# MoE layers: transposed router logits, shortened routing arithmetic, and new PSUM banks and waits for the second expert down product

A Trainium2 kernel in raw Bass, reviewed for correctness before it was run.

## The reference

~~~python
import jax, jax.numpy as jnp
from jax import lax
import numpy as np
D_MODEL = 1024
BATCH = 1
SEQ = 256
DEPTH = 2
CHUNK = 64
LOOKBACK_CHUNKS = 8
BAND = (LOOKBACK_CHUNKS + 1) * CHUNK
N_MIXERS = 2
N_HEADS = 16
HEAD_DIM = D_MODEL // N_HEADS
MAX_REL = 128
N_REL = 2 * MAX_REL + 1
SSM_GROUP = 16
SSM_GROUPS = D_MODEL // SSM_GROUP
SSM_STATE = 64
DT_MIN = 1e-3
DT_MAX = 1e-1
N_EXPERT_GROUPS = 4
EXPERTS_PER_GROUP = 8
N_EXPERTS = N_EXPERT_GROUPS * EXPERTS_PER_GROUP
TOP_K = 2
D_EXPERT = D_MODEL // 4
RMS_EPS = 1e-6
NEG_BIG = -1e30
kernel_name = "interleaved_chunkattn_s5_hiermoe"
def rms_norm(x, g):
    x32 = x.astype(jnp.float32)
    y = x32 * lax.rsqrt(jnp.mean(x32 * x32, axis=-1, keepdims=True) + RMS_EPS)
    return (y * g.astype(jnp.float32)).astype(x.dtype)
def chunked_rel_attention(h, w_qkv, w_o, rel_bias):
    b, s, _ = h.shape
    nc = s // CHUNK
    q, k, v = jnp.split(h @ w_qkv, 3, axis=-1)
    q = q.reshape(b, nc, CHUNK, N_HEADS, HEAD_DIM)
    pad = ((0, 0), (LOOKBACK_CHUNKS * CHUNK, 0), (0, 0))
    def gather_band(t):
        t = jnp.pad(t, pad).reshape(b, nc + LOOKBACK_CHUNKS, CHUNK, N_HEADS, HEAD_DIM)
        return jnp.concatenate([t[:, j:j + nc] for j in range(LOOKBACK_CHUNKS + 1)], axis=2)
    kb, vb = gather_band(k), gather_band(v)
    scores = jnp.einsum('bcqhd,bckhd->bhcqk', q, kb).astype(jnp.float32) * (HEAD_DIM ** -0.5)
    q_pos = LOOKBACK_CHUNKS * CHUNK + jnp.arange(CHUNK)
    dist = q_pos[:, None] - jnp.arange(BAND)[None, :]
    rel_idx = jnp.clip(dist, -MAX_REL, MAX_REL) + MAX_REL
    bias = rel_bias[:, rel_idx].astype(jnp.float32)
    key_chunk = jnp.arange(nc)[:, None] - LOOKBACK_CHUNKS + jnp.arange(BAND)[None, :] // CHUNK
    valid = key_chunk >= 0
    scores = jnp.where(valid[None, None, :, None, :], scores + bias[None, :, None], NEG_BIG)
    p = jax.nn.softmax(scores, axis=-1).astype(vb.dtype)
    o = jnp.einsum('bhcqk,bckhd->bcqhd', p, vb).reshape(b, s, D_MODEL)
    return o @ w_o
def _complex_affine_combine(e1, e2):
    a1r, a1i, b1r, b1i = e1
    a2r, a2i, b2r, b2i = e2
    ar = a2r * a1r - a2i * a1i
    ai = a2r * a1i + a2i * a1r
    br = a2r * b1r - a2i * b1i + b2r
    bi = a2r * b1i + a2i * b1r + b2i
    return (ar, ai, br, bi)
def s5_mixer(h, lambda_re, lambda_im, log_step, b_re, b_im, c_re, c_im, d_skip, w_out):
    bsz, s, _ = h.shape
    h32 = h.astype(jnp.float32)
    u = h32.reshape(bsz, s, SSM_GROUPS, SSM_GROUP)
    lam_re = jnp.minimum(lambda_re.astype(jnp.float32), -1e-4)
    lam_im = lambda_im.astype(jnp.float32)
    step = jnp.exp(log_step.astype(jnp.float32))[:, None]
    decay = jnp.exp(lam_re * step)
    ang = lam_im * step
    abar_re = decay * jnp.cos(ang)
    abar_im = decay * jnp.sin(ang)
    denom = lam_re * lam_re + lam_im * lam_im
    num_re = abar_re - 1.0
    f_re = ((num_re * lam_re + abar_im * lam_im) / denom)[..., None]
    f_im = ((abar_im * lam_re - num_re * lam_im) / denom)[..., None]
    br = b_re.astype(jnp.float32)
    bi = b_im.astype(jnp.float32)
    bbar_re = f_re * br - f_im * bi
    bbar_im = f_re * bi + f_im * br
    bu_re = jnp.einsum('blgc,gpc->blgp', u, bbar_re)
    bu_im = jnp.einsum('blgc,gpc->blgp', u, bbar_im)
    a_re = jnp.broadcast_to(abar_re, bu_re.shape)
    a_im = jnp.broadcast_to(abar_im, bu_im.shape)
    _, _, x_re, x_im = lax.associative_scan(_complex_affine_combine, (a_re, a_im, bu_re, bu_im), axis=1)
    y = (jnp.einsum('blgp,gcp->blgc', x_re, c_re.astype(jnp.float32))
         - jnp.einsum('blgp,gcp->blgc', x_im, c_im.astype(jnp.float32)))
    y = y.reshape(bsz, s, D_MODEL) + d_skip.astype(jnp.float32) * h32
    y = jax.nn.gelu(y).astype(h.dtype)
    a, g = jnp.split(y @ w_out, 2, axis=-1)
    return a * jax.nn.sigmoid(g)
def hierarchical_moe(h, w_group_router, b_group_router, w_expert_router, b_expert_router,
                     w_gate, w_up, w_down):
    bsz, s, d = h.shape
    t = h.reshape(-1, d)
    group_logits = (t @ w_group_router).astype(jnp.float32) + b_group_router.astype(jnp.float32)
    group_prob = jax.nn.softmax(group_logits, axis=-1)
    g_prob, g_idx = lax.top_k(group_prob, 1)
    exp_logits = (jnp.einsum('td,gde->tge', t, w_expert_router).astype(jnp.float32)
                  + b_expert_router.astype(jnp.float32))
    sel_logits = jnp.take_along_axis(exp_logits, g_idx[:, :, None], axis=1)[:, 0]
    top_logits, e_idx = lax.top_k(sel_logits, TOP_K)
    e_w = jax.nn.softmax(top_logits, axis=-1) * g_prob
    global_idx = g_idx * EXPERTS_PER_GROUP + e_idx
    gates = jnp.sum(jax.nn.one_hot(global_idx, N_EXPERTS, dtype=jnp.float32) * e_w[..., None], axis=1)
    out = jnp.zeros(t.shape, jnp.float32)
    for e in range(N_EXPERTS):
        hid = jax.nn.silu(t @ w_gate[e]) * (t @ w_up[e])
        out = out + gates[:, e:e + 1] * (hid @ w_down[e]).astype(jnp.float32)
    return out.astype(h.dtype).reshape(bsz, s, d)
def setup_inputs(seed: int = 0) -> dict:
    key = jax.random.key(seed)
    ks = jax.random.split(key, 24)
    n_attn = (DEPTH + 1) // 2
    n_ssm = DEPTH // 2
    D, F = D_MODEL, D_EXPERT
    nrm = jax.random.normal
    f32 = jnp.float32
    log_step = jax.random.uniform(ks[5], (n_ssm, SSM_GROUPS), f32,
                                  float(np.log(DT_MIN)), float(np.log(DT_MAX)))
    lam_im_base = jnp.pi * jnp.arange(SSM_STATE, dtype=f32)
    return {
        "x": nrm(ks[0], (BATCH, SEQ, D), f32),
        "norm_mix": 1.0 + 0.02 * nrm(ks[1], (DEPTH, D), f32),
        "norm_ffn": 1.0 + 0.02 * nrm(ks[2], (DEPTH, D), f32),
        "norm_final": 1.0 + 0.02 * nrm(ks[3], (D,), f32),
        "attn_w_qkv": nrm(ks[4], (n_attn, D, 3 * D), f32) * D ** -0.5,
        "attn_w_o": nrm(ks[6], (n_attn, D, D), f32) * D ** -0.5,
        "attn_rel_bias": 0.1 * nrm(ks[7], (n_attn, N_HEADS, N_REL), f32),
        "ssm_lambda_re": -0.5 + 0.01 * nrm(ks[8], (n_ssm, SSM_GROUPS, SSM_STATE), f32),
        "ssm_lambda_im": lam_im_base + 0.01 * nrm(ks[9], (n_ssm, SSM_GROUPS, SSM_STATE), f32),
        "ssm_log_step": log_step,
        "ssm_b_re": nrm(ks[10], (n_ssm, SSM_GROUPS, SSM_STATE, SSM_GROUP), f32) * (2 * SSM_GROUP) ** -0.5,
        "ssm_b_im": nrm(ks[11], (n_ssm, SSM_GROUPS, SSM_STATE, SSM_GROUP), f32) * (2 * SSM_GROUP) ** -0.5,
        "ssm_c_re": nrm(ks[12], (n_ssm, SSM_GROUPS, SSM_GROUP, SSM_STATE), f32) * SSM_STATE ** -0.5,
        "ssm_c_im": nrm(ks[13], (n_ssm, SSM_GROUPS, SSM_GROUP, SSM_STATE), f32) * SSM_STATE ** -0.5,
        "ssm_d": nrm(ks[14], (n_ssm, D), f32),
        "ssm_w_out": nrm(ks[15], (n_ssm, D, 2 * D), f32) * D ** -0.5,
        "moe_w_group_router": nrm(ks[16], (DEPTH, D, N_EXPERT_GROUPS), f32) * D ** -0.5,
        "moe_b_group_router": 0.01 * nrm(ks[17], (DEPTH, N_EXPERT_GROUPS), f32),
        "moe_w_expert_router": nrm(ks[18], (DEPTH, N_EXPERT_GROUPS, D, EXPERTS_PER_GROUP), f32) * D ** -0.5,
        "moe_b_expert_router": 0.01 * nrm(ks[19], (DEPTH, N_EXPERT_GROUPS, EXPERTS_PER_GROUP), f32),
        "moe_w_gate": nrm(ks[20], (DEPTH, N_EXPERTS, D, F), f32) * D ** -0.5,
        "moe_w_up": nrm(ks[21], (DEPTH, N_EXPERTS, D, F), f32) * D ** -0.5,
        "moe_w_down": nrm(ks[22], (DEPTH, N_EXPERTS, F, D), f32) * F ** -0.5,
    }
def reference(x, norm_mix, norm_ffn, norm_final, attn_w_qkv, attn_w_o, attn_rel_bias,
              ssm_lambda_re, ssm_lambda_im, ssm_log_step, ssm_b_re, ssm_b_im, ssm_c_re, ssm_c_im,
              ssm_d, ssm_w_out, moe_w_group_router, moe_b_group_router, moe_w_expert_router,
              moe_b_expert_router, moe_w_gate, moe_w_up, moe_w_down):
    h = x
    for i in range(DEPTH):
        j = i // N_MIXERS
        hn = rms_norm(h, norm_mix[i])
        if i % N_MIXERS == 0:
            mix = chunked_rel_attention(hn, attn_w_qkv[j], attn_w_o[j], attn_rel_bias[j])
        else:
            mix = s5_mixer(hn, ssm_lambda_re[j], ssm_lambda_im[j], ssm_log_step[j],
                           ssm_b_re[j], ssm_b_im[j], ssm_c_re[j], ssm_c_im[j],
                           ssm_d[j], ssm_w_out[j])
        h = h + mix
        hn = rms_norm(h, norm_ffn[i])
        h = h + hierarchical_moe(hn, moe_w_group_router[i], moe_b_group_router[i],
                                 moe_w_expert_router[i], moe_b_expert_router[i],
                                 moe_w_gate[i], moe_w_up[i], moe_w_down[i])
    return rms_norm(h, norm_final)
_drawn_inputs = setup_inputs
def setup_inputs(seed=0):
    import zlib
    import numpy as np
    out = dict(_drawn_inputs(seed))
    spreads = {}
    factors = {}
    for name, (base, spread) in spreads.items():
        noise = np.random.default_rng([zlib.crc32(name.encode()), seed]).standard_normal(out[name].shape)
        drawn = base * np.exp(spread * noise) if base else spread * noise
        out[name] = __import__('jax').numpy.asarray(drawn.astype(out[name].dtype))
    for name, factor in factors.items():
        out[name] = (out[name] * factor).astype(out[name].dtype)
    return out
~~~

## The kernel before

This version passed the check below.

Parts that the change does not touch are left out, as marked.

~~~python
from contextlib import ExitStack
import numpy as np
import concourse.bass as bass
from concourse import mybir
F32 = mybir.dt.float32
F32R = mybir.dt.float32r
I32 = mybir.dt.int32
ALU = mybir.AluOpType
ACT = mybir.ActivationFunctionType
AX = mybir.AxisListType
P = 128
D = 1024
T = 256
TT = T // P
KT = D // P
H, HD = 16, 64
HP = H // 2
CH = 64
MAXREL = 128
NREL = 2 * MAXREL + 1
G, GC, NS = 64, 16, 64
ST = G * NS // P
NCH = T // CH
EG, EPG = 4, 8
E = EG * EPG
F = D // 4
FT = F // P
CAP = 64
WINDOWS = T // CAP
QUAD = 4
QS = QUAD * CAP
NQ = E // QUAD
NR = EG + E
EPS = 1e-6
NEG = -1e30
RING = 4
SLOT = 3 * D * F // P
REV = 2 * T - 1 - P
WCOL = D // RING
HPS = WCOL // P
UNITS = 6
GU = 2 * D * F // P
TURNS = (2, 4)
def trunk_program(nc, a, out):
    ctx = ExitStack()
    with ctx:
        base = (nc.sbuf_base + 63) // 64 * 64
        where = [base]
        def fixed(name, shape, dt=F32):
            n = int(np.prod(shape[1:])) * 4
            t = nc.alloc_sbuf_tensor_at(name, shape, dt, offset=where[0])
            where[0] += (n + 63) // 64 * 64
            return t
        def sem(name):
            return ctx.enter_context(nc.semaphore(name))
        ring = fixed("ring", [P, RING, SLOT])
        x = fixed("x", [P, TT, D])
        normw = fixed("normw", [P, D])
        xnT_at = where[0]
        xnT = fixed("xnT", [P, KT, T])
        bT = fixed("bT", [P, 2, KT, P])
        cT = fixed("cT", [P, 2, ST, 2 * GC])
        q4 = fixed("q4", [P, 4 * T])
        par = fixed("par", [P, 5, ST])
        router_w = fixed("router_w", [P, 2, KT, NR])
        router_b = fixed("router_b", [P, 2, NR])
        ident = fixed("ident", [P, P])
        before = fixed("before", [P, P])
        ones = fixed("ones", [P, P])
        slot_iota = fixed("slot_iota", [P, CAP])
        rev_e = fixed("rev_e", [P, E])
        rev_g = fixed("rev_g", [P, EG])
        small = fixed("small", [P, 12, TT])
        lam = fixed("lam", [ST, 2, P])
        logstep = fixed("logstep", [ST, 2])
        dskip = fixed("dskip", [P, KT])
        rank = fixed("rank", [P, TT, E])
        gates = fixed("gates", [P, TT, E])
        route = fixed("route", [P, 6, TT, E])
        glog = fixed("glog", [P, TT, NR])
        sel = fixed("sel", [P, TT, E])
        count_i = fixed("count_i", [P, 2], I32)
        sc = fixed("sc", [P, 14, ST])
        arena = where[0]
        def at(name, shape, off, dt=F32):
            return nc.alloc_sbuf_tensor_at(name, shape, dt, offset=arena + 4 * off)
        qk = at("qk", [P, 2, 4, T], 0)
        v = at("v", [P, 2, TT, WCOL], 2048)
        oT = at("oT", [P, KT, T], 3072)
        bias = at("bias", [P, H, 3 * P], 5120)
# ... lines 91 to 94 left out
        rb_rev = at("rb_rev", [H, REV], 13952)
        xn = at("xn", [P, TT, D], 0)
        xg = at("xg", [P, KT, QS], 0)
        xh = at("xh", [P, TT, D], 2048, F32R)
        xl = at("xl", [P, TT, D], 4096, F32R)
        yh = at("yh", [P, 2, D], 6144, F32R)
        yl = nc.alloc_sbuf_tensor_at("yl", [P, 2, D], F32R, offset=xnT_at)
        pick = at("pick", [P, TT, QUAD, CAP], 10240, F32R)
        pickT = at("pickT", [P, 2, T], 10752, F32R)
        sg = at("sg", [P, 2, F], 11264)
        hid = at("hid", [P, 2, F], 11776)
        hidT = at("hidT", [P, 2, FT, P], 12288)
        gq = at("gq", [P, TT, QUAD], 12800)
        gslot = at("gslot", [P, 2], 12816)
        disc = at("disc", [ST, 12, P], 13856)
        b_blk = at("b_blk", [P, 2, ST, 2 * GC], 8192)
        c_raw = at("c_raw", [P, 2, KT, 2, NS], 8192)
        b_raw = at("b_raw", [P, 2, ST, GC], 12832)
        b_tmp = at("b_tmp", [P, 2, ST, GC], 13856)
        t_tmp = at("t_tmp", [P, ST * CH // 4], 14880)
        cosT = at("cosT", [P, ST, CH], 8192)
        sinT = at("sinT", [P, ST, CH], 12832)
        yT = at("yT", [P, KT, T], 0)
        decayT = at("decayT", [P, ST, CH], 2048)
        zb = at("zb", [P, 2, 2, 4 * T], 4096)
        qb = at("qb", [P, 2, 4 * T], 10240)
        sig = at("sig", [P, 2, WCOL], 14880)
        yb = at("yb", [P, 2, T], 12288)
        assert arena + 4 * 15392 <= nc.sbuf_usable_end, (arena, nc.sbuf_usable_end)
        ps = ctx.enter_context(nc.psum_tensor("ps", [P, 8, 512], F32))
        rev_dram = nc.dram_tensor("rev_bias", (H, REV), F32).ap()
        x_loaded, small_loaded = sem("x_loaded"), sem("small_loaded")
        braw_loaded, craw_loaded = sem("braw_loaded"), sem("craw_loaded")
        rb_loaded, rev_ready, rev_stored, bias_loaded = (sem(n) for n in ("rb_loaded", "rev_ready", "rev_stored", "bias_loaded"))
        normw0_loaded, normw_loaded = sem("normw0_loaded"), sem("normw_loaded")
        const_ready, pool_chain = sem("const_ready"), sem("pool_chain")
        dve_chain = sem("dve_chain")
        slot_full = [sem(f"slot_full{s}") for s in range(RING)]
        down_full = [sem(f"down_full{s}") for s in range(RING)]
        slot_free = [sem(f"slot_free{s}") for s in range(RING)]
        ms_ready, rms_ready, xn_ready = sem("ms_ready"), sem("rms_ready"), sem("xn_ready")
        xh_ready, xl_ready = sem("xh_ready"), sem("xl_ready")
        tr_done, tr_evac = sem("tr_done"), sem("tr_evac")
        qkv_done, qkv_evac = sem("qkv_done"), sem("qkv_evac")
        step_ready, step_exp, ang_ready, ang_sin = (sem(n) for n in ("step_ready", "step_exp", "ang_ready", "ang_sin"))
        par_ready, par_turned, c_turned, b_ready, b_turned, par_evac = (
            sem(n) for n in ("par_ready", "par_turned", "c_turned", "b_ready", "b_turned", "par_evac"))
        den_ready, inv_ready, bT_evac = sem("den_ready"), sem("inv_ready"), sem("bT_evac")
        s_done, nmax_ready, exp_done, p_ready, pt_done, pt_evac_a = (
            sem(n) for n in ("s_done", "nmax_ready", "exp_done", "p_ready", "pt_done", "pt_evac_a"))
        o_done, o_evac = sem("o_done"), sem("o_evac")
        proj_done, proj_added = sem("proj_done"), sem("proj_added")
        logit_done, sel_ready, rank_done = (sem(n) for n in ("logit_done", "sel_ready", "rank_done"))
        glog_ready, gexp_done, e2_ready, e2_done = (sem(n) for n in ("glog_ready", "gexp_done", "e2_ready", "e2_done"))
        count_ready = sem("count_ready")
        bu_done, bu_used, q_ready, q_used, y_done, y_used, gelu_in, gelu_done = (
            sem(n) for n in ("bu_done", "bu_used", "q_ready", "q_used", "y_done", "y_used", "gelu_in", "gelu_done"))
        glu_done, sig_done, glu_added = sem("glu_done"), sem("sig_done"), sem("glu_added")
        out_stored = sem("out_stored")
        q4_ready, z_ready, tables_ready = sem("q4_ready"), sem("z_ready"), sem("tables_ready")
        class MoeSems:
            def __init__(self, tag):
                self.pick_ready = sem(f"pick_ready_{tag}")
# ... lines 158 to 163 left out
                self.silu_done = sem(f"silu_done_{tag}")
                self.hid_ready = sem(f"hid_ready_{tag}")
                self.hT_done = sem(f"hT_done_{tag}")
                self.hT_evac = sem(f"hT_evac_{tag}")
                self.down_done = sem(f"down_done_{tag}")
                self.yh_done = sem(f"yh_done_{tag}")
                self.yl_done = sem(f"yl_done_{tag}")
                self.comb_done = sem(f"comb_done_{tag}")
                self.x_added = sem(f"x_added_{tag}")
# ... lines 173 to 194 left out
        def _(sp):
# ... lines 196 to 243 left out
            def experts(layer):
                S = main[layer]
# ... lines 246 to 257 left out
                R = more[layer]
# ... lines 259 to 284 left out
            for tt in range(TT):
                sp.wait_ge(xn_ready, 2 * 4 + tt + 1)
                sp.dma_start(out[0, tt * P:(tt + 1) * P, :], xn[:, tt, :]).then_inc(out_stored, 16)
            sp.wait_ge(out_stored, 16 * TT)
        @block.gpsimd
        def _(pool):
# ... lines 291 to 295 left out
            G_ = nc.gpsimd
            def discretise():
# ... lines 298 to 309 left out
                MAGIC = float(1.5 * 2 ** 23)
# ... lines 311 to 319 left out
                PI = float(np.nextafter(np.float32(np.pi), np.float32(0)))
                pc(G_.tensor_scalar(d[:, 6, :], ang, -PI, PI, ALU.max, ALU.min))
                pc(G_.tensor_scalar(t2, d[:, 6, :], 0.0, -2.0, ALU.min, ALU.mult))
                pc(G_.tensor_tensor(t1, d[:, 6, :], t2, ALU.add))
                G_.tensor_scalar(d[:, 7, :], t1, -1.0, float(np.pi / 2), ALU.mult, ALU.add).then_inc(ang_ready, 1)
                pool.wait_ge(ang_sin, 1)
                pool.wait_ge(step_exp, 2)
# ... lines 327 to 332 left out
                pc(G_.tensor_tensor(t2, li, li, ALU.mult))
                G_.tensor_tensor(den, t1, t2, ALU.add).then_inc(den_ready, 1)
                pool.wait_ge(inv_ready, 1)
                pc(G_.tensor_tensor(t1, nre, lr, ALU.mult))
# ... lines 337 to 421 left out
            for o in range(KT):
# ... lines 423 to 434 left out
                pc(nc.gpsimd.tensor_tensor(by_tile(q1), zi, si, ALU.mult))
                nc.gpsimd.tensor_tensor(q0, q0, q1, ALU.subtract).then_inc(q_ready, 1)
                pool.wait_ge(q_ready, 2 * o + 1)
                pc(nc.gpsimd.tensor_tensor(by_tile(q1), zi, co, ALU.mult))
                pool.wait_ge(q4_ready, o + 1)
                nc.gpsimd.tensor_tensor(q1, q1, q4[:], ALU.add).then_inc(q_ready, 1)
            pool.wait_ge(bu_used, 2 * KT)
            pool.wait_ge(z_ready, KT)
# ... lines 443 to 445 left out
        def _(act):
# ... lines 447 to 463 left out
            def evac_qkv(u):
# ... lines 465 to 468 left out
                if c < HPS:
                    dst = dst.rearrange("p (t q) -> p t q", t=TT)
                    src = src.rearrange("p (t q) -> p t q", t=TT)[:, :, ::-1]
                nc.scalar.copy(dst, src).then_inc(qkv_evac, 1)
            def exps(hp):
                act.wait_ge(nmax_ready, hp + 1)
# ... lines 475 to 480 left out
            def evac_pT(hp):
                act.wait_ge(pt_done, hp + 1)
                nc.scalar.copy(pT[:], ps[:, 5:7, 0:3 * P]).then_inc(pt_evac_a, 1)
            def evac_o(hp):
                act.wait_ge(o_done, hp + 1)
# ... lines 486 to 489 left out
            for s in range(1, RING + 1):
# ... lines 491 to 498 left out
                if s == 2:
                    act.wait_ge(small_loaded, 16 * 18)
                    act.wait_ge(rev_stored, 16)
                    nc.scalar.activation(disc[:, 0, 0:2], logstep[:], ACT.Exp).then_inc(step_exp, 1)
                if s == 3:
                    act.wait_ge(step_ready, 1)
                    nc.scalar.activation(disc[:, 2, :], disc[:, 1, :], ACT.Exp).then_inc(step_exp, 1)
            act.wait_ge(ang_ready, 1)
            nc.scalar.activation(disc[:, 8:10, :], disc[:, 6:8, :], ACT.Sin).then_inc(ang_sin, 1)
            def take_gathered(S, n, us):
                for u in us:
                    act.wait_ge(S.gath_done, 4 * n + u + 1)
                    nc.scalar.copy(xg[:, 2 * u:2 * u + 2, :], ps[:, u % 2, :].rearrange("p (c s) -> p c s", c=2))\
                      .then_inc(S.xg_evac, 1)
            def take_turned(S, n):
                act.wait_ge(S.turn_done, n + 1)
                nc.scalar.copy(pickT[:], ps[:, 5, :].rearrange("p (r t) -> p r t", r=2)).then_inc(S.pt_evac, 1)
            def moe_act(S, n, last):
                for r in range(2):
                    act.wait_ge(S.gu_done, 2 * n + r + 1)
                    nc.scalar.activation(sg[:, r, :], ps[:, 2 + r, 0:F], ACT.Silu).then_inc(S.silu_done, 1)
                for r in range(2):
                    act.wait_ge(S.hT_done, 2 * n + r + 1)
                    nc.scalar.copy(hidT[:, r], ps[:, 4 + r, 0:F].rearrange("p (j s) -> p j s", j=FT)).then_inc(S.hT_evac, 1)
                    if r == 0 and not last:
                        take_gathered(S, n + 1, (0, 1))
                for r in range(2):
                    act.wait_ge(S.down_done, 2 * n + r + 1)
                    act.wait_ge(S.gslot_ready, 2 * n + 2)
                    nc.scalar.activation(yh[:, r, :].rearrange("p (b n) -> p b n", b=2), ps[:, 6:8, :], ACT.Copy,
                                         scale=gslot[:, r:r + 1]).then_inc(S.yh_done, 1)
                    if r == 0 and not last:
                        take_gathered(S, n + 1, (2, 3))
                act.wait_ge(S.comb_done, 4 * n + 4)
                if not last:
                    take_turned(S, n + 1)
            def moe_start(S, n):
                take_gathered(S, n, range(4))
                take_turned(S, n)
            def layer_moe(layer):
                i = 2 * layer + 1
                norm_root(i)
                turn_evac(i)
                for tt in range(TT):
                    act.wait_ge(xn_ready, 2 * i + tt + 1)
                    nc.scalar.copy(xh[:, tt, :], xn[:, tt, :]).then_inc(xh_ready, 1)
                act.wait_ge(glog_ready, layer + 1)
                nc.scalar.activation(route[:, 0, :, 0:EG], route[:, 1, :, 0:EG], ACT.Exp).then_inc(gexp_done, 1)
                act.wait_ge(e2_ready, layer + 1)
                nc.scalar.activation(small[:, 9, :], small[:, 8, :], ACT.Exp).then_inc(e2_done, 1)
                moe_start(main[layer], 0)
                with act.Fori(0, NQ - 1) as it:
                    moe_act(main[layer], it, False)
                moe_act(main[layer], NQ - 1, True)
                act.wait_ge(count_ready, layer + 1)
                most = act.value_load(count_i[0:1, layer:layer + 1], min_val=0, max_val=T)
                with act.If(most > CAP):
                    with act.Fori(0, WINDOWS - 1) as w:
                        moe_start(more[layer], w * NQ)
# ... lines 558 to 579 left out
        def _(dve):
            lk = Chain(dve, dve_chain)
            V = nc.vector
            def norm(i):
                ss, ms, rt, r0, t0, t1, rs = (small[:, j, :] for j in (0, 1, 2, 3, 4, 5, 6))
                for tt in range(TT):
                    lk(V.tensor_tensor_reduce(out=xn[:, tt, :], in0=x[:, tt, :], in1=x[:, tt, :], scale=1.0, scalar=0.0,
                                              op0=ALU.mult, op1=ALU.add, accum_out=ss[:, tt:tt + 1]))
                V.tensor_scalar(ms, ss, 1.0 / D, EPS, ALU.mult, ALU.add).then_inc(ms_ready, 1)
                dve.wait_ge(rms_ready, i + 1)
                lk(V.reciprocal(r0, rt))
# ... lines 591 to 603 left out
            lk(V.tensor_copy(rb_rev[:, far:], rb_row[:, NREL - 1:0:-1]))
            V.tensor_copy(rb_rev[:, 0:far], rb_row[:, NREL - 1:NREL].to_broadcast([H, far])).then_inc(rev_ready, 1)
            dve.wait_ge(x_loaded, 16)
            norm(0)
# ... lines 608 to 610 left out
            def att_norm(hp):
# ... lines 612 to 614 left out
                for qt, w in ((0, slice(0, P)), (1, slice(P, 3 * P))):
                    n = w.stop - w.start
                    V.tensor_tensor(s_sb[:, b, :, w], s_sb[:, b, :, w],
                                    stat[:, 2, b, :, qt:qt + 1].to_broadcast([P, 2, n]), ALU.mult).then_inc(p_ready, 1)
            def att_max(hp):
                b = hp % 2
# ... lines 621 to 623 left out
                lk(V.scalar_tensor_tensor(out=s_sb[:, b], in0=ps[:, 3:5, 0:3 * P], scalar=HD ** -0.5,
                                          in1=bias[:, 2 * hp:2 * hp + 2, :], op0=ALU.mult, op1=ALU.add))
                lk(V.tensor_reduce(stat[:, 0, b, :, 0:1], s_sb[:, b, :, 0:P], AX.X, ALU.max, negate=True))
                V.tensor_reduce(stat[:, 0, b, :, 1:2], s_sb[:, b, :, P:3 * P], AX.X, ALU.max, negate=True)\
                 .then_inc(nmax_ready, 1)
            for hp in range(0, HP, HPS):
# ... lines 630 to 633 left out
            for u in range(2 * RING):
                s, tt = divmod(u, 2)
                dve.wait_ge(proj_done, u + 1)
                xs = x[:, tt, s * WCOL:(s + 1) * WCOL]
                V.tensor_tensor(xs, xs, ps[:, u % 3, 0:WCOL], ALU.add).then_inc(proj_added, 1)
            dve.wait_ge(proj_added, 2 * RING)
            dve.wait_ge(den_ready, 1)
            V.reciprocal(disc[:, 0, :], disc[:, 5, :]).then_inc(inv_ready, 1)
            def routing(layer):
                def bc(ap, n):
                    return ap.unsqueeze(2).to_broadcast([P, TT, n])
                r0, r1, r2, r3, r4, r5 = (route[:, j] for j in range(6))
                v0, v1, v2, v3 = (small[:, j, :] for j in (7, 8, 9, 10))
                m1 = small[:, 11, :]
                gl, el = glog[:, :, 0:EG], glog[:, :, EG:]
                dve.wait_ge(logit_done, layer + 1)
                lk(V.tensor_tensor(glog[:], ps[:, 2, 0:TT * NR].rearrange("p (t n) -> p t n", t=TT),
                                   router_b[:, layer].unsqueeze(1).to_broadcast([P, TT, NR]), ALU.add))
                lk(V.tensor_reduce(v0.unsqueeze(2), gl, AX.X, ALU.max))
                V.tensor_tensor(r1[:, :, 0:EG], gl, bc(v0, EG), ALU.subtract).then_inc(glog_ready, 1)
                lk(V.tensor_tensor(r2[:, :, 0:EG], gl, bc(v0, EG), ALU.is_equal))
                lk(V.tensor_tensor(r3[:, :, 0:EG], r2[:, :, 0:EG], rev_g[:].unsqueeze(1).to_broadcast([P, TT, EG]), ALU.mult))
                lk(V.tensor_reduce(v1.unsqueeze(2), r3[:, :, 0:EG], AX.X, ALU.max))
                lk(V.tensor_tensor(r2[:, :, 0:EG], rev_g[:].unsqueeze(1).to_broadcast([P, TT, EG]), bc(v1, EG), ALU.is_equal))
                dve.wait_ge(gexp_done, layer + 1)
                lk(V.tensor_reduce(v1.unsqueeze(2), r0[:, :, 0:EG], AX.X, ALU.add))
                lk(V.reciprocal(v3, v1))
                lk(V.tensor_scalar(r3[:, :, 0:EG], r2[:, :, 0:EG], 1.0, -NEG, ALU.subtract, ALU.mult))
                for tt in range(TT):
                    hot = r2[:, tt, 0:EG].unsqueeze(2).to_broadcast([P, EG, EPG])
                    low = r3[:, tt, 0:EG].unsqueeze(2).to_broadcast([P, EG, EPG])
                    e4 = r4[:, tt, :].rearrange("p (g e) -> p g e", g=EG)
                    lk(V.tensor_tensor(e4, el[:, tt, :].rearrange("p (g e) -> p g e", g=EG), hot, ALU.mult))
                    lk(V.tensor_tensor(e4, e4, low, ALU.add))
                reve = rev_e[:].unsqueeze(1).to_broadcast([P, TT, E])
                def first_max(src, top, hot):
                    lk(V.tensor_reduce(top.unsqueeze(2), src, AX.X, ALU.max))
                    lk(V.tensor_tensor(r3, src, bc(top, E), ALU.is_equal))
                    lk(V.tensor_tensor(r1, r3, reve, ALU.mult))
                    lk(V.tensor_reduce(v0.unsqueeze(2), r1, AX.X, ALU.max))
                    lk(V.tensor_tensor(hot, reve, bc(v0, E), ALU.is_equal))
                first_max(r4, m1, r5)
                lk(V.scalar_tensor_tensor(out=r0, in0=r5, scalar=2.0 * NEG, in1=r4, op0=ALU.mult, op1=ALU.add))
                first_max(r0, v2, r2)
                V.tensor_tensor(v1, v2, m1, ALU.subtract).then_inc(e2_ready, 1)
                V.tensor_tensor(sel[:], r5, r2, ALU.add).then_inc(sel_ready, 1)
                for tt in range(TT):
                    dve.wait_ge(xh_ready, 2 * layer + tt + 1)
                    V.tensor_tensor(xl[:, tt, :], xn[:, tt, :], xh[:, tt, :].bitcast(F32), ALU.subtract).then_inc(xl_ready, 1)
                dve.wait_ge(e2_done, layer + 1)
                lk(V.tensor_scalar(v0, v2, 1.0, None, ALU.add))
                lk(V.reciprocal(m1, v0))
                lk(V.tensor_tensor(v0, m1, v3, ALU.mult))
                lk(V.tensor_tensor(v1, v0, v2, ALU.mult))
                lk(V.tensor_tensor(r0, r5, bc(v0, E), ALU.mult))
                lk(V.tensor_tensor(r1, r2, bc(v1, E), ALU.mult))
                lk(V.tensor_tensor(gates[:], r0, r1, ALU.add))
                dve.wait_ge(rank_done, layer + 1)
                lk(V.tensor_scalar(r0, ps[:, 3, 0:TT * E].rearrange("p (t e) -> p t e", t=TT), 1.0, None, ALU.add))
                lk(V.tensor_tensor(r1, r0, sel[:], ALU.mult))
                lk(V.tensor_scalar(rank[:], r1, -1.0, None, ALU.add))
                lk(V.tensor_reduce(r0[:, 0, 0:1], ps[:, 3, TT * E:(TT + 1) * E], AX.X, ALU.max))
                V.tensor_copy(count_i[:, layer:layer + 1], r0[:, 0, 0:1]).then_inc(count_ready, 1)
                dve.wait_ge(count_ready, layer + 1)
            def make_pick(S, n, it):
                V.tensor_copy(gq[:], gates[:, :, bass.ds(QUAD * it, QUAD)]).then_inc(S.pick_ready, 1)
                for tt in range(TT):
                    rk = rank[:, tt, bass.ds(QUAD * it, QUAD)].unsqueeze(2).to_broadcast([P, QUAD, CAP])
                    V.tensor_tensor(pick[:, tt], slot_iota[:].unsqueeze(1).to_broadcast([P, QUAD, CAP]), rk,
                                    ALU.is_equal).then_inc(S.pick_ready, 1)
            def take_gslot(S, n):
                dve.wait_ge(S.turn_done, n + 1)
                for h in range(2):
                    part = slice(CAP * h, CAP * (h + 1))
                    V.tensor_copy(gslot[part, :], ps[part, 4, 256 + h:256 + h + 7:6]).then_inc(S.gslot_ready, 1)
            def moe_start(S, n, it, w=None):
                if w is None:
                    dve.sem_inc(S.x_added, 4)
                make_pick(S, n, it)
                take_gslot(S, n)
            def moe_dve(S, n, it, last):
                if not last:
                    make_pick(S, n + 1, it + 1)
                for r in range(2):
                    dve.wait_ge(S.silu_done, 2 * n + r + 1)
                    V.tensor_tensor(hid[:, r, :], sg[:, r, :], ps[:, 2 + r, F:2 * F], ALU.mult).then_inc(S.hid_ready, 1)
                dve.wait_ge(S.gslot_ready, 2 * n + 2)
                for r in range(2):
                    dve.wait_ge(S.yh_done, 2 * n + r + 1)
                    V.scalar_tensor_tensor(out=yl[:, r, :].rearrange("p (b n) -> p b n", b=2), in0=ps[:, 6:8, :],
                                           scalar=gslot[:, r:r + 1],
                                           in1=yh[:, r, :].bitcast(F32).rearrange("p (b n) -> p b n", b=2),
                                           op0=ALU.mult, op1=ALU.subtract).then_inc(S.yl_done, 1)
                dve.wait_ge(S.yl_done, 2 * n + 2)
                if not last:
                    take_gslot(S, n + 1)
                for u in range(4):
                    tt, h = divmod(u, 2)
                    dve.wait_ge(S.comb_done, 4 * n + u + 1)
                    xs = x[:, tt, 512 * h:512 * (h + 1)]
                    V.tensor_tensor(xs, xs, ps[:, (0, 1, 6, 7)[u], :], ALU.add).then_inc(S.x_added, 1)
                dve.wait_ge(S.x_added, 4 * n + 8)
            def take_constants():
                dve.wait_ge(c_turned, 1)
                for r in range(2):
                    for half in range(2):
                        for g2 in range(2):
                            part = slice(NS * g2, NS * (g2 + 1))
                            src = ps[part, 2 * r + half, :].rearrange("p (s g c) -> p s g c", g=2, c=GC)[:, :, g2, :]
                            rows = slice(16 * half, 16 * (half + 1))
                            cols = slice(GC * g2, GC * (g2 + 1))
                            if r == 0:
                                lk(V.tensor_copy(cT[part, 0, rows, cols], src))
                            else:
                                lk(V.tensor_scalar(cT[part, 1, rows, cols], src, -1.0, None, ALU.mult))
                dve.wait_ge(par_turned, 1)
                V.tensor_copy(par[:], ps[:, 6, 0:5 * ST].rearrange("p (j s) -> p j s", j=5)).then_inc(par_evac, 1)
            def layer_moe(layer):
# ... lines 752 to 754 left out
                S = main[layer]
# ... lines 756 to 803 left out
            def step(o):
# ... lines 805 to 830 left out
                for k in range(NCH):
                    for r, part in enumerate((zr, zi)):
                        part = part[:, n * k:n * (k + 1)]
                        ins = V.tensor_tensor_scan(part, dq, part, 0.0, ALU.mult, ALU.add)
                        ins.then_inc(z_ready if (k == NCH - 1 and r) else dve_chain, 1)
                        if not (k == NCH - 1 and r):
                            lk.n += 1
# ... lines 838 to 845 left out
            def finish(o):
# ... lines 847 to 849 left out
                V.scalar_tensor_tensor(out=yb[:, o % 2, :], in0=xnT[:, o, :], scalar=dskip[:, o:o + 1],
                                       in1=ps[:, 4 + o % 2, 0:T], op0=ALU.mult, op1=ALU.add).then_inc(gelu_in, 1)
            def glu(u):
                s, tt = divmod(u, TT)
                dve.wait_ge(sig_done, u + 1)
                xs = x[:, tt, s * WCOL:(s + 1) * WCOL]
                lk(V.tensor_tensor(sig[:, u % 2, :], sig[:, u % 2, :], ps[:, 6 + u % 2, 0:WCOL], ALU.mult))
                V.tensor_tensor(xs, xs, sig[:, u % 2, :], ALU.add).then_inc(glu_added, 1)
            for o in range(KT):
                step(o)
# ... lines 860 to 869 left out
        def _(pe):
# ... lines 871 to 937 left out
            def project(u, kts):
# ... lines 939 to 949 left out
                for kt in kts:
                    ins = mm(ps[:, u % 3, 0:WCOL], oT[:, kt, tt * P:(tt + 1) * P], w[:, kt, :],
                             start=(kt == 0), stop=(kt == KT - 1))
                if kts[-1] == KT - 1:
                    ins.then_inc(proj_done, 1)
# ... lines 955 to 959 left out
            for s in range(1, RING + 1):
# ... lines 961 to 963 left out
                for i, (step, arg) in enumerate(steps):
                    if s < RING or step is not qkv:
                        step(arg)
                    else:
                        part, u = divmod(i // 2, 3)
                        project(u, range(3 * part, 3 * part + 3))
            pe.wait_ge(o_evac, HP)
            for u in range(2 * RING):
                project(u, range(6 if u < 3 else 0, KT))
            def router(layer):
                pe.wait_ge(small_loaded, 16 * 18)
                for tt in range(TT):
                    for kt in range(KT):
                        ins = mm(ps[:, 2, tt * NR:(tt + 1) * NR], xnT[:, kt, tt * P:(tt + 1) * P],
                                 router_w[:, layer, kt, :], start=(kt == 0), stop=(kt == KT - 1))
                ins.then_inc(logit_done, 1)
                pe.wait_ge(sel_ready, layer + 1)
                mm(ps[:, 3, 0:E], before[:], sel[:, 0, :], start=True, stop=True)
                mm(ps[:, 3, E:2 * E], before[:], sel[:, 1, :], start=True, stop=False)
                mm(ps[:, 3, E:2 * E], ones[:], sel[:, 0, :], start=False, stop=True)
                mm(ps[:, 3, 2 * E:3 * E], ones[:], sel[:, 0, :], start=True, stop=False)
                mm(ps[:, 3, 2 * E:3 * E], ones[:], sel[:, 1, :], start=False, stop=True).then_inc(rank_done, 1)
            def gather(S, n, us):
                xs = [t[:].rearrange("p t (q c) -> p t q c", c=KT) for t in (xh, xl)]
                for u in us:
                    if u >= 2:
                        pe.wait_ge(S.xg_evac, 4 * n + u - 1)
                    for c in range(2):
                        for i in range(2 * TT):
                            part, tt = divmod(i, TT)
                            ins = mm(ps[:, u % 2, c * QS:(c + 1) * QS], xs[part][:, tt, :, 2 * u + c],
                                     pick[:, tt].rearrange("p e s -> p (e s)"), start=(i == 0), stop=(i == 2 * TT - 1))
                    ins.then_inc(S.gath_done, 1)
            def turn_pick(S, n):
                for r in range(2):
                    for tt in range(TT):
                        nc.tensor.transpose(ps[:, 5, (2 * r + tt) * P:(2 * r + tt + 1) * P],
                                            pick[:, tt, 2 * r:2 * r + 2].rearrange("p e s -> p (e s)").bitcast(F32), ident[:])
                for r in range(2):
                    for tt in range(TT):
# ... lines 1004 to 1012 left out
            def moe_pe(S, n, start, dstart, per, dper, last):
                pe.wait_ge(S.xg_evac, 4 * n + 4)
                pe.wait_ge(S.gslot_ready, 2 * n + 2)
                for r in range(2):
                    for h in range(2):
                        pe.wait_ge(S.full[2 * r + h], start + per * (n + 1))
                    for c in range(KT):
                        for h in range(2):
                            s = 2 * r + h
                            w = ring[:, s, 0:GU].rearrange("p (u c f) -> p u c f", u=2, c=KT)[:, :, c, :]
                            ins = mm(ps[CAP * h:CAP * (h + 1), 2 + r, :], xg[:, c, CAP * s:CAP * (s + 1)], w,
                                     start=(c == 0), stop=(c == KT - 1))
                    ins.then_inc(S.gu_done, 1)
                def turn_hidden(r):
                    pe.wait_ge(S.hid_ready, 2 * n + r + 1)
                    for j in range(FT):
                        ins = nc.tensor.transpose(ps[:, 4 + r, j * P:(j + 1) * P], hid[:, r, j:F:FT], ident[:])
                    ins.then_inc(S.hT_done, 1)
                def down_product(r):
                    pe.wait_ge(S.hT_evac, 2 * n + r + 1)
                    if r:
                        pe.wait_ge(S.yl_done, 2 * n + 1)
                    for h in range(2):
                        pe.wait_ge(S.dfull[2 * r + h], dstart + dper * (n + 1))
                    for j in range(FT):
                        for b in range(2):
                            for h in range(2):
                                s = 2 * r + h
                                w = ring[:, s, GU:SLOT].rearrange("p (j d) -> p j d", j=FT)[:, j, 512 * b:512 * (b + 1)]
                                ins = mm(ps[CAP * h:CAP * (h + 1), 6 + b, :], hidT[:, r, j, CAP * h:CAP * (h + 1)], w,
                                         start=(j == 0), stop=(j == FT - 1))
                    ins.then_inc(S.down_done, 1)
                def combine(us, parts):
                    for u in us:
                        tt, b = divmod(u, 2)
                        for i in parts:
                            r, y = i // 2, (yh, yl)[i % 2]
                            ins = mm(ps[:, (0, 1, 6, 7)[u], :], pickT[:, r, tt * P:(tt + 1) * P],
                                     y[:, r, 512 * b:512 * (b + 1)], start=(i == 0), stop=(i == 3))
                        if parts[-1] == 3:
                            ins.then_inc(S.comb_done, 1)
                pe.wait_ge(S.x_added, 4 * n + 4)
                turn_hidden(0)
                if not last:
                    pe.wait_ge(S.pick_ready, 3 * n + 6)
                    gather(S, n + 1, (0, 1))
                pe.wait_ge(S.pt_evac, n + 1)
                turn_hidden(1)
                down_product(0)
                if not last:
                    gather(S, n + 1, (2, 3))
                down_product(1)
                if not last:
                    turn_pick(S, n + 1)
                    pe.wait_ge(S.xg_evac, 4 * n + 8)
                combine((0, 1), (0, 1))
                pe.wait_ge(S.yh_done, 2 * n + 2)
                combine((0, 1), (2,))
                pe.wait_ge(S.yl_done, 2 * n + 2)
                combine((0, 1), (3,))
                combine((2, 3), (0, 1, 2, 3))
            def banks_free(n):
                S = main[0]
                pe.wait_ge(S.x_added, 4 * n + 4)
                pe.wait_ge(S.xg_evac, 4 * n + 4)
            def turn_constants():
                banks_free(TURNS[0])
                pe.wait_ge(craw_loaded, 64)
                for r in range(2):
                    for i in range(KT):
                        ins = nc.tensor.transpose(ps[:, 2 * r + i // 4, (i % 4) * P:(i % 4 + 1) * P],
                                                  c_raw[:, r, i].rearrange("p u n -> p (u n)"), ident[:])
                ins.then_inc(c_turned, 1)
                pe.wait_ge(par_ready, 1)
                for j, src in enumerate((4, 1, 2, 9, 8)):
                    ins = nc.tensor.transpose(ps[:, 6, j * ST:(j + 1) * ST], disc[:, src, :], ident[0:ST, 0:ST])
                ins.then_inc(par_turned, 1)
                pe.wait_ge(par_evac, 1)
# ... lines 1091 to 1099 left out
            def layer_moe(layer):
                turn(2 * layer + 1)
                router(layer)
                pe.wait_ge(xl_ready, 2 * layer + 2)
                def one_pass(n, last):
                    moe_pe(main[layer], n, full_before(layer), 16 * NQ * layer, 32, 16, last)
# ... lines 1106 to 1188 left out
_INS = ["x", "norm_mix", "norm_ffn", "norm_final", "attn_w_qkv", "attn_w_o", "attn_rel_bias", "ssm_lambda_re",
# ... lines 1190 to 1192 left out
def kernel(**inputs):
# ... lines 1194 to 1197 left out
    for name in _INS:
        arr = np.ascontiguousarray(inputs[name])
        arrays[f"in_{name}"] = arr
        aps[name] = nc.dram_tensor(f"in_{name}", arr.shape, mybir.dt.from_np(arr.dtype), kind="ExternalInput").ap()
    out = nc.dram_tensor("out_0", (1, T, D), F32, kind="ExternalOutput").ap()
# ... lines 1203 to 1206 left out
~~~

## The change

The change shortens the serial path through each MoE layer. Router logits are now computed as one [36, 256] accumulation with `router_w` stationary, copied to `logT` and transposed back. The group masking becomes a single `min`, and the `xl` split and the group softmax sum move to where the Vector engine would otherwise wait. The second down product gets banks 2 and 3, which are free once the hidden product is formed, so it need not wait for the first pair's results to leave banks 6 and 7.

~~~diff
--- before.py
+++ after.py
@@ -77,8 +77,9 @@
         rank = fixed("rank", [P, TT, E])
         gates = fixed("gates", [P, TT, E])
         route = fixed("route", [P, 6, TT, E])
         glog = fixed("glog", [P, TT, NR])
+        gexp = fixed("gexp", [P, TT, EG])
         sel = fixed("sel", [P, TT, E])
         count_i = fixed("count_i", [P, 2], I32)
         sc = fixed("sc", [P, 14, ST])
         arena = where[0]
@@ -101,8 +102,9 @@
         yl = nc.alloc_sbuf_tensor_at("yl", [P, 2, D], F32R, offset=xnT_at)
         pick = at("pick", [P, TT, QUAD, CAP], 10240, F32R)
         pickT = at("pickT", [P, 2, T], 10752, F32R)
         sg = at("sg", [P, 2, F], 11264)
+        logT = at("logT", [P, T], 11776)
         hid = at("hid", [P, 2, F], 11776)
         hidT = at("hidT", [P, 2, FT, P], 12288)
         gq = at("gq", [P, TT, QUAD], 12800)
         gslot = at("gslot", [P, 2], 12816)
@@ -120,8 +122,10 @@
         qb = at("qb", [P, 2, 4 * T], 10240)
         sig = at("sig", [P, 2, WCOL], 14880)
         yb = at("yb", [P, 2, T], 12288)
         assert arena + 4 * 15392 <= nc.sbuf_usable_end, (arena, nc.sbuf_usable_end)
+        def down_banks(r):
+            return slice(2, 4) if r else slice(6, 8)
         ps = ctx.enter_context(nc.psum_tensor("ps", [P, 8, 512], F32))
         rev_dram = nc.dram_tensor("rev_bias", (H, REV), F32).ap()
         x_loaded, small_loaded = sem("x_loaded"), sem("small_loaded")
         braw_loaded, craw_loaded = sem("braw_loaded"), sem("craw_loaded")
@@ -144,8 +148,9 @@
             sem(n) for n in ("s_done", "nmax_ready", "exp_done", "p_ready", "pt_done", "pt_evac_a"))
         o_done, o_evac = sem("o_done"), sem("o_evac")
         proj_done, proj_added = sem("proj_done"), sem("proj_added")
         logit_done, sel_ready, rank_done = (sem(n) for n in ("logit_done", "sel_ready", "rank_done"))
+        logit_evac, logits_turned = sem("logit_evac"), sem("logits_turned")
         glog_ready, gexp_done, e2_ready, e2_done = (sem(n) for n in ("glog_ready", "gexp_done", "e2_ready", "e2_done"))
         count_ready = sem("count_ready")
         bu_done, bu_used, q_ready, q_used, y_done, y_used, gelu_in, gelu_done = (
             sem(n) for n in ("bu_done", "bu_used", "q_ready", "q_used", "y_done", "y_used", "gelu_in", "gelu_done"))
@@ -524,9 +529,9 @@
                         take_gathered(S, n + 1, (0, 1))
                 for r in range(2):
                     act.wait_ge(S.down_done, 2 * n + r + 1)
                     act.wait_ge(S.gslot_ready, 2 * n + 2)
-                    nc.scalar.activation(yh[:, r, :].rearrange("p (b n) -> p b n", b=2), ps[:, 6:8, :], ACT.Copy,
+                    nc.scalar.activation(yh[:, r, :].rearrange("p (b n) -> p b n", b=2), ps[:, down_banks(r), :], ACT.Copy,
                                          scale=gslot[:, r:r + 1]).then_inc(S.yh_done, 1)
                     if r == 0 and not last:
                         take_gathered(S, n + 1, (2, 3))
                 act.wait_ge(S.comb_done, 4 * n + 4)
@@ -541,10 +546,12 @@
                 turn_evac(i)
                 for tt in range(TT):
                     act.wait_ge(xn_ready, 2 * i + tt + 1)
                     nc.scalar.copy(xh[:, tt, :], xn[:, tt, :]).then_inc(xh_ready, 1)
+                act.wait_ge(logit_done, layer + 1)
+                nc.scalar.copy(logT[0:NR, :], ps[0:NR, 2, 0:T]).then_inc(logit_evac, 1)
                 act.wait_ge(glog_ready, layer + 1)
-                nc.scalar.activation(route[:, 0, :, 0:EG], route[:, 1, :, 0:EG], ACT.Exp).then_inc(gexp_done, 1)
+                nc.scalar.activation(gexp[:], gexp[:], ACT.Exp).then_inc(gexp_done, 1)
                 act.wait_ge(e2_ready, layer + 1)
                 nc.scalar.activation(small[:, 9, :], small[:, 8, :], ACT.Exp).then_inc(e2_done, 1)
                 moe_start(main[layer], 0)
                 with act.Fori(0, NQ - 1) as it:
@@ -645,27 +652,23 @@
                 r0, r1, r2, r3, r4, r5 = (route[:, j] for j in range(6))
                 v0, v1, v2, v3 = (small[:, j, :] for j in (7, 8, 9, 10))
                 m1 = small[:, 11, :]
                 gl, el = glog[:, :, 0:EG], glog[:, :, EG:]
-                dve.wait_ge(logit_done, layer + 1)
-                lk(V.tensor_tensor(glog[:], ps[:, 2, 0:TT * NR].rearrange("p (t n) -> p t n", t=TT),
+                for tt in range(TT):
+                    dve.wait_ge(xh_ready, 2 * layer + tt + 1)
+                    V.tensor_tensor(xl[:, tt, :], xn[:, tt, :], xh[:, tt, :].bitcast(F32), ALU.subtract).then_inc(xl_ready, 1)
+                dve.wait_ge(logits_turned, layer + 1)
+                lk(V.tensor_tensor(glog[:], ps[:, 4, 0:TT * NR].rearrange("p (t n) -> p t n", t=TT),
                                    router_b[:, layer].unsqueeze(1).to_broadcast([P, TT, NR]), ALU.add))
                 lk(V.tensor_reduce(v0.unsqueeze(2), gl, AX.X, ALU.max))
-                V.tensor_tensor(r1[:, :, 0:EG], gl, bc(v0, EG), ALU.subtract).then_inc(glog_ready, 1)
+                V.tensor_tensor(gexp[:], gl, bc(v0, EG), ALU.subtract).then_inc(glog_ready, 1)
                 lk(V.tensor_tensor(r2[:, :, 0:EG], gl, bc(v0, EG), ALU.is_equal))
                 lk(V.tensor_tensor(r3[:, :, 0:EG], r2[:, :, 0:EG], rev_g[:].unsqueeze(1).to_broadcast([P, TT, EG]), ALU.mult))
                 lk(V.tensor_reduce(v1.unsqueeze(2), r3[:, :, 0:EG], AX.X, ALU.max))
                 lk(V.tensor_tensor(r2[:, :, 0:EG], rev_g[:].unsqueeze(1).to_broadcast([P, TT, EG]), bc(v1, EG), ALU.is_equal))
-                dve.wait_ge(gexp_done, layer + 1)
-                lk(V.tensor_reduce(v1.unsqueeze(2), r0[:, :, 0:EG], AX.X, ALU.add))
-                lk(V.reciprocal(v3, v1))
-                lk(V.tensor_scalar(r3[:, :, 0:EG], r2[:, :, 0:EG], 1.0, -NEG, ALU.subtract, ALU.mult))
-                for tt in range(TT):
-                    hot = r2[:, tt, 0:EG].unsqueeze(2).to_broadcast([P, EG, EPG])
-                    low = r3[:, tt, 0:EG].unsqueeze(2).to_broadcast([P, EG, EPG])
-                    e4 = r4[:, tt, :].rearrange("p (g e) -> p g e", g=EG)
-                    lk(V.tensor_tensor(e4, el[:, tt, :].rearrange("p (g e) -> p g e", g=EG), hot, ALU.mult))
-                    lk(V.tensor_tensor(e4, e4, low, ALU.add))
+                lk(V.tensor_scalar(r3[:, :, 0:EG], r2[:, :, 0:EG], 3e38, NEG, ALU.mult, ALU.add))
+                lk(V.tensor_tensor(r4.rearrange("p t (g e) -> p t g e", g=EG), el.rearrange("p t (g e) -> p t g e", g=EG),
+                                   r3[:, :, 0:EG].unsqueeze(3).to_broadcast([P, TT, EG, EPG]), ALU.min))
                 reve = rev_e[:].unsqueeze(1).to_broadcast([P, TT, E])
                 def first_max(src, top, hot):
                     lk(V.tensor_reduce(top.unsqueeze(2), src, AX.X, ALU.max))
                     lk(V.tensor_tensor(r3, src, bc(top, E), ALU.is_equal))
@@ -676,11 +679,11 @@
                 lk(V.scalar_tensor_tensor(out=r0, in0=r5, scalar=2.0 * NEG, in1=r4, op0=ALU.mult, op1=ALU.add))
                 first_max(r0, v2, r2)
                 V.tensor_tensor(v1, v2, m1, ALU.subtract).then_inc(e2_ready, 1)
                 V.tensor_tensor(sel[:], r5, r2, ALU.add).then_inc(sel_ready, 1)
-                for tt in range(TT):
-                    dve.wait_ge(xh_ready, 2 * layer + tt + 1)
-                    V.tensor_tensor(xl[:, tt, :], xn[:, tt, :], xh[:, tt, :].bitcast(F32), ALU.subtract).then_inc(xl_ready, 1)
+                dve.wait_ge(gexp_done, layer + 1)
+                lk(V.tensor_reduce(v3.unsqueeze(2), gexp[:], AX.X, ALU.add))
+                lk(V.reciprocal(v3, v3))
                 dve.wait_ge(e2_done, layer + 1)
                 lk(V.tensor_scalar(v0, v2, 1.0, None, ALU.add))
                 lk(V.reciprocal(m1, v0))
                 lk(V.tensor_tensor(v0, m1, v3, ALU.mult))
@@ -688,10 +691,10 @@
                 lk(V.tensor_tensor(r0, r5, bc(v0, E), ALU.mult))
                 lk(V.tensor_tensor(r1, r2, bc(v1, E), ALU.mult))
                 lk(V.tensor_tensor(gates[:], r0, r1, ALU.add))
                 dve.wait_ge(rank_done, layer + 1)
-                lk(V.tensor_scalar(r0, ps[:, 3, 0:TT * E].rearrange("p (t e) -> p t e", t=TT), 1.0, None, ALU.add))
-                lk(V.tensor_tensor(r1, r0, sel[:], ALU.mult))
+                lk(V.scalar_tensor_tensor(out=r1, in0=ps[:, 3, 0:TT * E].rearrange("p (t e) -> p t e", t=TT), scalar=1.0,
+                                          in1=sel[:], op0=ALU.add, op1=ALU.mult))
                 lk(V.tensor_scalar(rank[:], r1, -1.0, None, ALU.add))
                 lk(V.tensor_reduce(r0[:, 0, 0:1], ps[:, 3, TT * E:(TT + 1) * E], AX.X, ALU.max))
                 V.tensor_copy(count_i[:, layer:layer + 1], r0[:, 0, 0:1]).then_inc(count_ready, 1)
                 dve.wait_ge(count_ready, layer + 1)
@@ -719,9 +722,9 @@
                     V.tensor_tensor(hid[:, r, :], sg[:, r, :], ps[:, 2 + r, F:2 * F], ALU.mult).then_inc(S.hid_ready, 1)
                 dve.wait_ge(S.gslot_ready, 2 * n + 2)
                 for r in range(2):
                     dve.wait_ge(S.yh_done, 2 * n + r + 1)
-                    V.scalar_tensor_tensor(out=yl[:, r, :].rearrange("p (b n) -> p b n", b=2), in0=ps[:, 6:8, :],
+                    V.scalar_tensor_tensor(out=yl[:, r, :].rearrange("p (b n) -> p b n", b=2), in0=ps[:, down_banks(r), :],
                                            scalar=gslot[:, r:r + 1],
                                            in1=yh[:, r, :].bitcast(F32).rearrange("p (b n) -> p b n", b=2),
                                            op0=ALU.mult, op1=ALU.subtract).then_inc(S.yl_done, 1)
                 dve.wait_ge(S.yl_done, 2 * n + 2)
@@ -971,13 +974,16 @@
             for u in range(2 * RING):
                 project(u, range(6 if u < 3 else 0, KT))
             def router(layer):
                 pe.wait_ge(small_loaded, 16 * 18)
+                for kt in range(KT):
+                    ins = mm(ps[0:NR, 2, 0:T], router_w[:, layer, kt, :], xnT[:, kt, :], start=(kt == 0), stop=(kt == KT - 1))
+                ins.then_inc(logit_done, 1)
+                pe.wait_ge(logit_evac, layer + 1)
                 for tt in range(TT):
-                    for kt in range(KT):
-                        ins = mm(ps[:, 2, tt * NR:(tt + 1) * NR], xnT[:, kt, tt * P:(tt + 1) * P],
-                                 router_w[:, layer, kt, :], start=(kt == 0), stop=(kt == KT - 1))
-                ins.then_inc(logit_done, 1)
+                    ins = nc.tensor.transpose(ps[:, 4, tt * NR:(tt + 1) * NR], logT[0:NR, tt * P:(tt + 1) * P],
+                                              ident[0:NR, 0:NR])
+                ins.then_inc(logits_turned, 1)
                 pe.wait_ge(sel_ready, layer + 1)
                 mm(ps[:, 3, 0:E], before[:], sel[:, 0, :], start=True, stop=True)
                 mm(ps[:, 3, E:2 * E], before[:], sel[:, 1, :], start=True, stop=False)
                 mm(ps[:, 3, E:2 * E], ones[:], sel[:, 0, :], start=False, stop=True)
@@ -1029,18 +1035,16 @@
                         ins = nc.tensor.transpose(ps[:, 4 + r, j * P:(j + 1) * P], hid[:, r, j:F:FT], ident[:])
                     ins.then_inc(S.hT_done, 1)
                 def down_product(r):
                     pe.wait_ge(S.hT_evac, 2 * n + r + 1)
-                    if r:
-                        pe.wait_ge(S.yl_done, 2 * n + 1)
                     for h in range(2):
                         pe.wait_ge(S.dfull[2 * r + h], dstart + dper * (n + 1))
                     for j in range(FT):
                         for b in range(2):
                             for h in range(2):
                                 s = 2 * r + h
                                 w = ring[:, s, GU:SLOT].rearrange("p (j d) -> p j d", j=FT)[:, j, 512 * b:512 * (b + 1)]
-                                ins = mm(ps[CAP * h:CAP * (h + 1), 6 + b, :], hidT[:, r, j, CAP * h:CAP * (h + 1)], w,
+                                ins = mm(ps[CAP * h:CAP * (h + 1), down_banks(r).start + b, :], hidT[:, r, j, CAP * h:CAP * (h + 1)], w,
                                          start=(j == 0), stop=(j == FT - 1))
                     ins.then_inc(S.down_done, 1)
                 def combine(us, parts):
                     for u in us:
@@ -1060,8 +1064,9 @@
                 turn_hidden(1)
                 down_product(0)
                 if not last:
                     gather(S, n + 1, (2, 3))
+                pe.wait_ge(S.hid_ready, 2 * n + 2)
                 down_product(1)
                 if not last:
                     turn_pick(S, n + 1)
                     pe.wait_ge(S.xg_evac, 4 * n + 8)
~~~

## The check

The check is the build for the chip, then a run in the instruction-level simulator with its race detector on. The run must end, and the outputs must be finite and agree with the reference within bounds. The ways it can end:

A. it passes
B. a data race: two accesses to the same memory (SBUF, PSUM or DRAM) that nothing orders, a PSUM bank conflict among them
C. a semaphore race: a wait that different increments can meet, or an increment or clear that is not ordered with a wait and can change what the wait sees
D. deadlock or hang: instructions wait on each other for ever, whether the build finds the cycle, the simulator stops, or the run times out
E. NaN or inf turns up in an output or on the way
F. wrong values: finite, but they differ from the reference by more than the check allows
G. a read of memory that was never written or still holds another tile's data, or an access out of bounds
H. the build refuses the kernel: no space, an operand or instruction that the hardware rules do not allow, or a check of the builder such as low-precision accumulation
I. the chip stops the program with an error

## The review, before the run

**Down banks (`down_banks`).** Pair 0 writes banks 6–7 and pair 1 writes banks 2–3.
- Earlier readers of 2–3 in the same pass are the Silu on ACT and the `hid` product on DVE. DVE waits on `silu_done`, and PE waits `hid_ready >= 2n+2` before `down_product(1)`. Safe.
- The next pass's gate/up writes to 2–3 follow `pe.wait_ge(S.yl_done, 2 * n + 2)`. By then the last `yh` and `yl` reads of 2–3 are done. Safe.
- `combine((2, 3), ...)` writes 6–7 after that same wait. Safe.
- `turn_constants` uses banks 0–3 and 6 after `x_added >= 12`. DVE reaches that count only after `yl_done` of pass 1. Safe.

**The removed wait.** `down_product(1)` lost `pe.wait_ge(S.yl_done, 2 * n + 1)`. That wait protected banks 6–7, but it also ordered the operands of the first combine.
- `combine((0, 1), (0, 1))` has `r, y = i // 2, (yh, yl)[i % 2]`, so it reads `yh[:, 0]` and `yl[:, 0]`.
- ACT writes `yh[:, 0]` and signals `yh_done = 2n+1`. DVE writes `yl[:, 0]` and signals `yl_done = 2n+1`.
- PE's waits in pass n up to that combine are `xg_evac`, `gslot_ready`, `full`, `x_added >= 4n+4`, `hid_ready`, `pick_ready`, `pt_evac`, `hT_evac`, `dfull` and `xg_evac >= 4n+8`.
- The last `yl_done` value PE has seen is 2(n-1)+2 = 2n, from the previous pass. DVE signals `hid_ready` before it writes `yl`, so that wait does not help.
- `xg_evac >= 4n+8` comes from ACT copies issued after `yh` of pair 0, so it may cover `yh[:, 0]`. It says nothing about DVE's `yl[:, 0]`.
- On the last pass (`last=True`) even that wait is absent. ACT finishes both `hT_evac` copies before it starts `yh`, so neither `yh[:, 0]` nor `yl[:, 0]` is ordered before PE reads it.
- The `yh_done` and `yl_done` waits at 2n+2 come only after this first combine.

The eight wide matmuls of `down_product(1)` probably take longer than the two evacuations, so values might come out right. Nothing enforces that, and a race detector needs an ordering edge. This place deserves the least trust.

**Router.** The shapes hold: `[128,36]` stationary, `[128,256]` moving, output `ps[0:36, 2, 0:256]`, within one bank. The transposes use `ident[0:36, 0:36]` and write 72 columns of bank 4. `logit_done`, `logit_evac` and `logits_turned` each rise once per layer against waits of `layer + 1`.
- Bank 4 is next written by `turn_pick` or `turn_hidden`, after `pick_ready`, which DVE signals after its logit read. Safe.
- `logT` shares bytes with `hid`. `hid` is written only after DVE has passed `logits_turned`. Earlier arena users there (attention scratch, `qb`) finish before the norm that feeds the router.
- Only partitions 0–35 of `logT` are written and read.

**Routing.**
- `gexp` passes DVE to ACT to DVE through `glog_ready` and `gexp_done`. Moving the sum later makes no cycle, since ACT's Exp needs only `glog_ready`.
- `v3` is `small[:, 10]`, while ACT writes `small[:, 9]`. They are disjoint.
- The mask gives 3e38 - 1e30, still finite, for the chosen group and -1e30 elsewhere. `min` keeps the logit or -1e30, as before.
- The fused `(ps + 1) * sel` has one PSUM input and equals the old pair of operations.
- The earlier `xl` write follows `xh_ready`. Its bytes held `oT`/`bias` or `zb`, finished by then.

**Space.** The fixed buffers come to about 150,272 bytes and the arena to 61,568. `gexp` adds 64, giving about 211,904 plus the base against roughly 212,992. It should fit.

Chances: A 7%, B 85%, C 1%, D 1%, E 1%, F 2%, G 1%, H 2%, I 0%.

Forecast: B

## The result

The version failed with a data race.

~~~text
RaceCondition: Single-core race (core 0)
READ(yl_91) without proper synchronization with prior op WRITE(yl_91) which is DVE instruction #133, but this READ is only synchronized with DVE instructions through #132.
Prior Instruction I-1762 : DVE TensorScalarPtr wait:S[yh_done_l0]>=R[DVE_tmp_1752] out=[dt.float32r@yl_91_set:[[2048, 128], [1, 1024]]] in=[dt.float32@ps_set+3072:[[4096, 128], [1, 1024]], dt.float32@gslot_99_set:[[2, 128], [1, 1]], dt.float32@yh_90_set:[[2048, 128], [1, 1024]]] op0=AluOpType.mult reverse0=False op1=AluOpType.subtract reverse1=False apply_transpose=False is_tensor_scalar_addr=False is_scalar_tensor_tensor=True is_tensor_tensor_scan=False negate_second_output=False  update:S[yl_done_l0]++1
Current Instruction I-3737 :  PE Matmult out=[dt.float32@ps_set:[[4096, 128], [1, 512]]] in=[dt.float32r@yl_91_set:[[2048, 128], [1, 512]], dt.float32r@pickT_93_set:[[512, 128], [1, 128]]] start_tensor_calc=False stop_tensor_calc=False tile_size=(128, 128) tile_position=(0, 0) 
~~~

## The repair

A later version passed the same check. Against the failing version:

~~~diff
--- before.py
+++ after.py
@@ -1064,18 +1064,19 @@
                 turn_hidden(1)
                 down_product(0)
                 if not last:
                     gather(S, n + 1, (2, 3))
                 pe.wait_ge(S.hid_ready, 2 * n + 2)
                 down_product(1)
                 if not last:
                     turn_pick(S, n + 1)
                     pe.wait_ge(S.xg_evac, 4 * n + 8)
+                pe.wait_ge(S.yl_done, 2 * n + 1)
                 combine((0, 1), (0, 1))
                 pe.wait_ge(S.yh_done, 2 * n + 2)
                 combine((0, 1), (2,))
                 pe.wait_ge(S.yl_done, 2 * n + 2)
                 combine((0, 1), (3,))
                 combine((2, 3), (0, 1, 2, 3))
             def banks_free(n):
                 S = main[0]
                 pe.wait_ge(S.x_added, 4 * n + 4)
~~~

## Why

**The fault.** Before the change, `down_product(1)` ran `pe.wait_ge(S.yl_done, 2 * n + 1)` before its matmuls. It kept the second product off banks 6 and 7 until the first pair's `yh` and `yl` had been taken from them. Because it came earlier in PE's program than `combine((0, 1), (0, 1))`, it also guaranteed that `yl[:, 0]` was written before that combine read it. The change gave the second product banks 2 and 3 and deleted the wait. The bank reason was gone, but the operand reason was not.

**The two accesses in the message.**
- The earlier one writes `yl_91` at offset 0. Its PSUM input is `ps_set+3072`, which is bank 6 (6 × 512), and it waits on `yh_done_l0`. That is the `scalar_tensor_tensor` of `moe_dve` for `r = 0`.
- The later one is a PE matmul into bank 0 with `yl_91` at offset 0 and `pickT_93` at offset 0, neither starting nor stopping its group. That is `u = 0`, `i = 1` of `combine((0, 1), (0, 1))`, where `(yh, yl)[i % 2]` is `yl` and `r = i // 2` is 0.

**Why nothing orders them.**
1. `moe_dve` forms `hid` for both values of `r`, signalling `hid_ready` up to 2n+2. It then writes `yl[:, 0]`, taking `yl_done` to 2n+1.
2. PE's last wait on DVE's work before the combine is `pe.wait_ge(S.hid_ready, 2 * n + 2)`. It covers the second `hid` product and nothing after it.
3. The waits shown between that and the combine are those on `hT_evac` and `dfull` in `down_product(1)` and, when the pass is not the last, `pe.wait_ge(S.xg_evac, 4 * n + 8)`. ACT raises `hT_evac` and `xg_evac`, and ACT does not wait for pass n's `yl` before those copies. `dfull` guards the down weights in `ring`.
4. The highest `yl_done` PE has waited for is 2n, at the end of the previous pass.

The message says the read is synchronized with DVE "through #132" and that the write is #133. That fits #132 being the second `hid` product, which the code issues just before the `yl` write. The DVE numbering itself is not shown.

**The operand `yh[:, 0]`.** In passes other than the last, ACT issues the copies that bring `xg_evac` to 4n+7 and 4n+8 after `yh` of pair 0, so that operand is covered. In the last pass that wait is skipped, and `yh[:, 0]` is also unordered before the combine. No run reported this second gap.

**The repair.** It adds one line, `pe.wait_ge(S.yl_done, 2 * n + 1)`, directly before the first combine. `yl_done` reaches 2n+1 only when DVE has finished `yl[:, 0]` of pass n. DVE in turn waited for `yh_done` 2n+1 first, so the same wait covers `yh[:, 0]` in the last pass too. This is a cure: the reader now waits on the writer's completion. It adds no cycle, because the writer needs only `down_product(0)`, issued earlier on PE, and work that precedes it. `down_product(1)` still runs without waiting for the first pair's evacuation, so the purpose of the change survives.

**Lines with no part in it.** The transposed router logits and `logT`, `gexp`, the `min` mask, the fused rank expression, the moved `xl` split, `down_banks`, and the new `hid_ready` wait all stand in the repaired version, which passed.

**Not settled.** The trip of the expert loop is not shown. The register in the DVE wait suggests the rolled loop rather than the last pass. Whether the values would have come out right in the failing order was not run.

## On a chip

Yes, it could do harm: the Trainium skill's architecture overview says the engines run in parallel and are ordered only by semaphores, so PE may read `yl[:, 0]` before DVE has written it. It would then use the previous pass's residues, or in a layer's first pass the `xnT` data in the same bytes, and give wrong sums with no error. Whether the eight matmuls of `down_product(1)` always leave DVE enough time is not shown.

## The review in hindsight

The review named both the fault and the letter. The deciding step was to ask what else the deleted wait had been ordering: "That wait protected banks 6–7, but it also ordered the operands of the first combine." It then listed the PE waits of the pass up to the combine, found that the last `yl_done` seen was 2n, and noted that "DVE signals `hid_ready` before it writes `yl`". The message's #132 and #133 agree with that last remark.

It also separated the two operands correctly. `xg_evac >= 4n+8` can cover `yh[:, 0]` but not `yl[:, 0]`, and the last pass lacks even that wait. The "may" there could have been firmer: ACT's program order puts the copies of gathers 2 and 3 after `yh` of pair 0, so the wait does cover it. This did not affect the forecast.

The items it marked safe in the router, the routing arithmetic and the bank reuse all remain in the version that passed.

## What to carry to other kernels

When a change moves a result to another PSUM bank and drops the wait that guarded the old one, list every later instruction on that engine that relied on the wait, including readers of SBUF operands made by the same producer. For each such reader, find the last semaphore value the engine has waited for and compare it with the value the writer raises. A wait on an earlier signal from the same engine, such as `hid_ready` before `yl_done`, does not cover that engine's later writes. Check the last trip separately, since waits under `if not last` are absent there.
